# A change to a kernel

A Trainium2 kernel in raw Bass. Each change is traced through the code before it is run; then its result is given, and at the end why.

## The inputs

From the reference program:

~~~python
D_MODEL = 1024
BATCH = 1
SEQ = 256
DEPTH = 2
NORM_EPS = 1e-6
CONV_WIDTH = 4
DN_HEADS = 4
DN_HEAD_DIM = 128
DN_WIDTH = DN_HEADS * DN_HEAD_DIM
DN_CHUNK = 64
MB_HEADS = 4
MB_HEAD_DIM = 128
MB_WIDTH = MB_HEADS * MB_HEAD_DIM
MB_BLOCK = 256
MB_TOP_K = 3
MB_QUERY_BLOCK = 16
MB_SCALE = MB_HEAD_DIM ** -0.5
ROPE_THETA = 500000.0
ROPE_DIMS = MB_HEAD_DIM // 4
LRU_WIDTH = 512
LRU_GROUPS = 8
LRU_GROUP_DIM = LRU_WIDTH // LRU_GROUPS
LRU_C = 8.0
N_BRANCH = 3
FFN_HIDDEN = -(-8 * D_MODEL // (3 * 256)) * 256
IN_SPLIT_WIDTHS = (DN_WIDTH, DN_WIDTH, DN_WIDTH, DN_WIDTH, DN_HEADS, DN_HEADS,
                   MB_WIDTH, MB_WIDTH, MB_WIDTH, LRU_WIDTH, LRU_WIDTH, N_BRANCH * D_MODEL)
IN_COLS = sum(IN_SPLIT_WIDTHS)
kernel_name = 'hybrid_deltanet_moba_rglru_block'
~~~

The reference program's inputs, by name, type and shape:

~~~text
x: float32 [1, 256, 1024]
norm_mix: float32 [2, 1024]
w_in: float32 [2, 1024, 7688]
b_gate: float32 [2, 3072]
dn_conv: float32 [2, 4, 1536]
dn_a_log: float32 [2, 4]
dn_dt_bias: float32 [2, 4]
dn_norm: float32 [2, 128]
dn_out: float32 [2, 512, 1024]
mb_out: float32 [2, 512, 1024]
lru_conv_w: float32 [2, 4, 512]
lru_conv_b: float32 [2, 512]
lru_w_r: float32 [2, 8, 64, 64]
lru_b_r: float32 [2, 512]
lru_w_i: float32 [2, 8, 64, 64]
lru_b_i: float32 [2, 512]
lru_lambda: float32 [2, 512]
lru_out: float32 [2, 512, 1024]
w_o: float32 [2, 1024, 1024]
norm_ffn: float32 [2, 1024]
ffn_in: float32 [2, 1024, 5632]
ffn_down: float32 [2, 2816, 1024]
norm_final: float32 [1024]
~~~

## The kernel

This version passes the check below. Parts that the changes do not touch are left out, as marked.

~~~python
from contextlib import ExitStack
import numpy as np
import concourse.bass as bass
from concourse import mybir
F32 = mybir.dt.float32
F32R = mybir.dt.float32r
I32 = mybir.dt.int32
ALU = mybir.AluOpType
ACT = mybir.ActivationFunctionType
AX = mybir.AxisListType.X
P = 128
D = 1024
T = 256
L = 2
# ... lines 15 to 17 left out
TAPS = 4
EPS = 1e-6
FFN = 2816
KT = D // P
HALF = 1024
C_IN = 30
C_Y = 6
C_WO = 4
PAIRS = FFN // 256
C_FFN = 3 * PAIRS
CH = C_IN + C_Y + C_WO + C_FFN
NH = 2 * CH
FFN0 = C_IN + C_Y + C_WO
# ... lines 31 to 33 left out
MV0 = 26
CONVS, LX = (2, 3, 0, 1, 4, 5), (12, 13)
# ... lines 36 to 39 left out
TQ, TK, TV, TMQ, TMK, TMV, TLX, TLY, TZ, TG = 0, 4, 8, 12, 16, 20, 24, 28, 32, 36
NT = 60
OFF = {}
def _place(names):
    at = 0
    for name, n in names:
        OFF[name] = at
        at += n
    return at
NPAR = _place([("conv", 16 * TAPS), ("convb", 4), ("br", 4), ("bi", 4), ("lam", 4),
# ... lines 50 to 56 stand in the diff
NCON = _at
class Signal:
    def __init__(self, sem, name, known):
        self.sem, self.name = sem, name
        self.marks = known.get(name, {})
        self.n, self.new, self.layer = 0, {}, -1
    def up(self, step=None, layer=None):
        self.n += 1
        if step is not None:
            self.mark(step, layer)
        return self.sem, 1
    def mark(self, step, layer=None):
        self.new[self.layer if layer is None else layer, step] = self.n
    def at(self, layer, step):
# ... lines 71 to 77 stand in the diff
            return ctx.enter_context(nc.sbuf_tensor(name, shape, dt))
        def sem(name):
            return ctx.enter_context(nc.semaphore(name))
        raw = sb("raw", [P, RING, HALF])
        whi = sb("whi", [P, RING, HALF], F32R)
        wlo = sb("wlo", [P, RING, HALF], F32R)
        x = sb("x", [P, 2, D])
        ahi = sb("ahi", [P, KT, T], F32R)
        alo = sb("alo", [P, KT, T], F32R)
        proj = sb("proj", [P, NT, T])
# ... lines 88 to 96 stand in the diff
        Rm = sb("Rm", [P, 8, SUB])
        inv = sb("inv", [P, 8, P])
        attnT = sb("attnT", [P, 8, P])
        Vb = sb("Vb", [P, 8, HD])
        Kend = sb("Kend", [P, HEADS, HD])
        small = sb("small", [P, 308])
        wab = sb("wab", [P, KT, 16], F32R)
# ... lines 104 to 112 stand in the diff
        AC = Signal(sem("scalar_done"), "ac", known)
        PO = Signal(sem("gpsimd_done"), "po", known)
        signals = (PE, DV, AC, PO)
        block = ctx.enter_context(nc.Block())
        def c_(name, n=None, p=slice(0, P)):
            return con[p, CON[name]:CON[name] + n]
        def p_(name, i=0, n=1, p=slice(0, P)):
            return par[p, OFF[name] + i:OFF[name] + i + n]
        sm = {}
        at = 0
# ... lines 123 to 130 left out
        def tiles(t, n, p=slice(0, P)):
            return proj[p, t:t + n, :]
        def flat(ap):
            return ap.rearrange("p a b -> p (a b)")
# ... lines 135 to 140 left out
        def each(ap, n):
            return ap.unsqueeze(2).broadcast_to([ap.shape[0], ap.shape[1], n])
        ROT, AB, E1, NC, N01, CM, XM = 48, 44, 36, 40, 42, 44, 46
        SQJ, XS = 52, 36
        PR, PT, VTOK = 48, 54, 8
# ... lines 146 to 148 left out
        JUNK, FINAL, XW = 44, TZ, 8
        lower, upper = slice(0, 64), slice(64, 128)
        halves = ((0, lower), (1, upper))
        def b3(i, g):
            return bank[i][:, :].rearrange("p (g c) -> p g c", g=g)
# ... lines 154 to 164 left out
        TH, HID = 0, 4
# ... lines 166 to 179 left out
        def in_copied(c):
            if c in CONVS:
                return DV, ("conv", CONVS.index(c))
            if c in LX:
                return DV, ("xc", LX.index(c))
            return AC, ("in", c)
        def xt_of(kt):
            return bank[kt // 2][:, (kt % 2) * T:(kt % 2 + 1) * T]
        def landed(m):
            return loaded_raw[m % RING], 16 * (m // RING + 1)
        @block.sync
        def _(sp):
            def load(m):
# ... lines 193 to 203 stand in the diff
            sp.dma_start(con[:, :], consts).then_inc(loaded_con, 16)
            load(4)
            for l in range(L):
                if l:
                    sp.wait_ge(*AC.at(l - 1, ("in", 29)))
                    sp.wait_ge(*DV.at(l - 1, ("mixed", 3)))
                sp.dma_start(par[:, :], params[l]).then_inc(loaded_par, 16)
                for k in range(NH):
                    if l * NH + k + RING < NM:
                        load(l * NH + k + RING)
# ... lines 214 to 221 stand in the diff
        def _(pe):
            def products(dst, wcol, m, hi, lo, first, last):
                pe.matmul(dst, whi_of(m)[:, wcol], hi, start=first, stop=False, skip_group_check=True)
                pe.matmul(dst, whi_of(m)[:, wcol], lo, start=False, stop=False, skip_group_check=True)
                return pe.matmul(dst, wlo_of(m)[:, wcol], hi, start=False, stop=last, skip_group_check=True)
            def wait_split(l, k):
                pe.wait_ge(*DV.at("w", ("lo", l * NH + k)))
            def cols(j):
                return slice(j * P, (j + 1) * P)
            def by_output(l, k, dst, start_kt):
                for i in range(4):
                    kt = start_kt + i
# ... lines 234 to 237 left out
            def y_half(l, k, base):
                c = k // 2 - C_IN
                br = c % 3
                for i in range(2):
                    kt = (k % 2) * 2 + i
# ... lines 243 to 247 left out
            def by_tokens(l, k, hi, lo, first):
                m = l * NH + k
                for t in range(2):
                    tok = slice(t * P, (t + 1) * P)
# ... lines 252 to 257 left out
            def by_tokens_last(l, k, hi, lo, between):
                for t in range(2):
                    tok = slice(t * P, (t + 1) * P)
# ... lines 261 to 273 left out
            def gate_up_first(l, k, q, between):
                for t in range(2):
                    tok = slice(t * P, (t + 1) * P)
                    for h in range(2):
                        m = l * NH + k - 1 + h
                        for n in range(2):
                            kt, col = 2 * (q - 1 + h) + n, slice(n * 512, (n + 1) * 512)
                            pe.wait_ge(*DV.at(l, ("ffn", "lo", t, kt)))
# ... lines 282 to 295 left out
            def gate_up(l, k, j, q):
                m = l * NH + k
                for t in range(2):
                    tok = slice(t * P, (t + 1) * P)
# ... lines 300 to 302 left out
                    for n in range(2):
                        kt, col = 2 * q + n, slice(n * 512, (n + 1) * 512)
# ... lines 305 to 313 left out
                    PE.mark(("bulk", k))
            def turn_hidden(l, j):
                for t in range(2):
# ... lines 317 to 336 stand in the diff
                m, tok = l * NH + k, slice(t * P, (t + 1) * P)
                for n in range(2):
                    kt, col = 2 * q + n, slice(n * 512, (n + 1) * 512)
                    if k < 4:
                        pe.wait_ge(*DV.at(l, ("mix", "lo", t, kt)))
                    pe.matmul(dst, ahi[:, kt, tok], whi_of(m)[:, col], start=kt == 0, stop=False, skip_group_check=True)
                    pe.matmul(dst, ahi[:, kt, tok], wlo_of(m)[:, col], start=False, stop=False, skip_group_check=True)
# ... lines 344 to 367 left out
                    ins.then_inc(*PE.up(("bulk", k)))
                else:
                    PE.mark(("bulk", k))
# ... lines 371 to 391 stand in the diff
                    pe.wait_ge(*DV.at(l, "gcol"))
                    pe.wait_ge(*DV.at(l, ("zs", 1)))
                    for g in range(8):
# ... lines 395 to 408 left out
                if k == 15:
                    pe.wait_ge(*AC.at(l, "dif"))
                    for g in range(8):
                        h, m = divmod(g, 2)
                        tok = proj[:, TK + h, m * P:(m + 1) * P]
                        ins = exact(b3(4 + g // 4, 4)[:, g % 4, :], tok, tok)
                    ins.then_inc(*PE.up("kk"))
                if k == 21:
                    pe.wait_ge(*AC.at(l, "kend"))
                    for g in range(8):
                        h, m = divmod(g, 2)
# ... lines 420 to 426 stand in the diff
                        h, m = divmod(g, 2)
                        ins = turn(2, g, proj[:, TV + h, m * P:(m + 1) * P])
                    ins.then_inc(*PE.up("vT"))
# ... lines 430 to 453 left out
                if k == 31:
# ... lines 455 to 457 left out
                    for h in range(HEADS):
                        exact(b3(6, 4)[:, h, :], proj[:, TMQ + h, 0:P], proj[:, TMK + h, 0:P])
                        ins = exact(bank[2 + h // 2][:, (h % 2) * T:(h % 2 + 1) * T], proj[:, TMQ + h, P:T], proj[:, TMK + h, :])
                    ins.then_inc(*PE.up("scores"))
                if k == 35:
                    pe.wait_ge(*DV.at(l, "probs"))
# ... lines 464 to 470 stand in the diff
                    vt, pt = wide(VTOK, 4), wide(PT, 6)
                    for h in range(HEADS):
                        d0 = bank[2 + h // 2][:, (h % 2) * T:(h % 2) * T + P]
                        d1 = bank[2 + h // 2][:, (h % 2) * T + P:(h % 2 + 1) * T]
                        exact(d0, vt[:, h, :], pt[:, h, :])
                        exact(d1, vt[:, h, :], pt[:, 4 + 2 * h, :], True, False)
                        ins = exact(d1, vt[:, 4 + h, :], pt[:, 5 + 2 * h, :], False, True)
# ... lines 478 to 522 left out
                    for h in range(HEADS):
                        for m in range(2):
                            ins = turn(6, 2 * h + m, wide(OZ, 4)[:, 4 * m + h, :])
                    ins.then_inc(*PE.up("oT"))
# ... lines 527 to 536 stand in the diff
                        if k == 0:
                            z_tokens(l)
                        side(l, k)
                        continue
                    wait_split(l, k)
                    if MV0 <= k < MV0 + 4:
# ... lines 543 to 598 left out
        def _(act):
            def hi(m):
                act.wait_ge(*landed(m))
                if m >= RING:
                    act.wait_ge(*PE.at((m - RING) // NH, ("bulk", (m - RING) % NH)))
                act.copy(whi_of(m), raw_of(m)).then_inc(*AC.up(("hi", m), "w"))
            def square(l, t, c):
                act.activation(flat(tiles(JUNK + 4 * t + 2 * c, 2)), x[:, t, c * 512:(c + 1) * 512], ACT.Square,
                               accum_out=sm["s4"][:, 2 * t + c:2 * t + c + 1]).then_inc(*AC.up(("sq4", t, c)))
            def x_round(l, step, nidx, t, kts):
                tok = slice(t * P, (t + 1) * P)
                for kt in kts:
                    if kt % 2 == 0:
                        act.wait_ge(*PE.at(l, (step, "xT", t, kt // 2)))
                    act.activation(ahi[:, kt, tok], xt_of(kt)[:, tok], ACT.Copy,
# ... lines 614 to 624 stand in the diff
                hi(l * NH + AHEAD - 1 if l else 0)
                x_scaled(l, 0)
                x_round(l, "mix", 2 * l, 0, (0, 1))
                if l == 0:
                    hi(1)
                x_round(l, "mix", 2 * l, 0, (2, 3, 4, 5))
                if l == 0:
                    hi(2)
# ... lines 633 to 639 stand in the diff
                if l == 0:
                    hi(3)
                x_scaled(l, 1)
                x_round(l, "mix", 2 * l, 1, range(KT))
            def ffn_norm(l):
                for t in range(2):
                    x_round(l, "ffn", 2 * l + 1, t, range(KT))
                for t in range(2):
                    squares("ffn", t)
            def wab_hi(l):
                if l == 0:
                    act.wait_ge(loaded_ab, 16)
                act.copy(wab[:, :, 0:8], rab[:, l, :, :]).then_inc(*AC.up("wabh"))
# ... lines 653 to 655 left out
            def taps(l, k):
                if k in CONV_AT:
# ... lines 658 to 661 left out
                    for i in range(2):
                        act.activation(tmp[:, c % 2, i * T:(i + 1) * T], in_bank(CONVS[c])[:, i * T:(i + 1) * T], ACT.Copy,
                                       scale=p_("conv", TAPS * (2 * CONVS[c] + i) + 3)).then_inc(*AC.up(("tap", c)))
                if k in (AT[12] + 2, AT[13] + 2):
# ... lines 666 to 669 left out
                    for i in range(2):
                        t = 2 * (c - 12) + i
                        act.activation(proj[:, XC + t, :], in_bank(c)[:, i * T:(i + 1) * T], ACT.Identity, bias=p_("convb", t),
                                       scale=p_("conv", TAPS * (12 + t) + 3)).then_inc(*AC.up(("xtap", c - 12)))
            def side(l, k):
                if k == 0:
                    wab_hi(l)
                if k == 3:
                    act.wait_ge(loaded_par, l * 16 + 16)
                    act.activation(sm["anex"], p_("alog", 0, 4), ACT.Exp).then_inc(*AC.up("anex"))
                if k == 5:
                    act.wait_ge(*DV.at(l, "aabs"))
                    act.activation(sm["e"], sm["vabs"], ACT.Exp, scale=-1.0).then_inc(*AC.up())
                    act.activation(sm["bcol"], sm["bcol"], ACT.Tanh, scale=0.5).then_inc(*AC.up("aexp"))
                if k - 1 in CONV_AT:
                    c = CONV_AT.index(k - 1)
                    act.wait_ge(*DV.at(l, ("conv", c)))
                    act.activation(tmq[:, :], tmp[:, c % 2, :], ACT.Tanh, scale=0.5).then_inc(*AC.up(("tanh", c)))
                if k == 12:
                    act.wait_ge(*PE.at(l, "gbc"))
                    for g in range(8):
                        act.activation(wide(E1, 4)[:, g, :], b3(4 + g // 4, 4)[:, g % 4, :], ACT.Identity, bias=sm["gneg"][:, g:g + 1]).then_inc(*AC.up("dif"))
                    act.activation(sm["egc"], sm["gcol"], ACT.Exp).then_inc(*AC.up())
                if k == 13:
                    act.wait_ge(*PO.at(l, "causal"))
# ... lines 695 to 702 left out
                if k == 16:
                    act.wait_ge(*DV.at(l, "decay"))
                    for h in range(HEADS):
                        act.activation(Kend[:, h, :], b3(6 + h // 2, 4)[:, 2 * h % 4, :], ACT.Copy, scale=wide(E1, 4)[:, 2 * h, P - 1:P]).then_inc(*AC.up("kend"))
                if 20 <= k <= 29 and k % 2 == 0:
                    act.wait_ge(*PE.at(l, ("X", (k - 20) // 2)))
                    act.copy(mat(XM), b3(4, 8)).then_inc(*AC.up(("xcopy", (k - 20) // 2)))
                if k == 30:
                    act.wait_ge(*PE.at(l, "XN"))
                    act.copy(mat(XM)[upper, :, :], b3(4, 8)[upper, :, :]).then_inc(*AC.up("xn"))
# ... lines 713 to 719 stand in the diff
                        act.activation(Vb[:, g, :], b3(2 + g // 4, 4)[:, g % 4, :], ACT.Copy, scale=sm["vsc"][:, g:g + 1]).then_inc(*AC.up("vb"))
                if k in (AT[6] + 2, AT[7] + 2, AT[8] + 2, AT[9] + 2, AT[14] + 2, AT[15] + 2):
# ... lines 722 to 728 stand in the diff
                if k == 33:
                    act.wait_ge(*DV.at(l, "rowmax"))
                    pr = flat(tiles(PR, 6))
                    for g in range(8):
                        a, b = (g * P, g * P + P) if g < 4 else (512 + (g - 4) * T, 512 + (g - 3) * T)
                        act.activation(pr[:, a:b], pr[:, a:b], ACT.Exp, bias=sm["mx"][:, g:g + 1], scale=HD ** -0.5,
                                       accum_out=sm["rs"][:, g:g + 1]).then_inc(*AC.up())
                    AC.mark("exp")
                if k == 32:
                    act.wait_ge(*PE.at(l, ("vn", 0)))
                    act.copy(flat(tiles(VN0, 2)), bank[7][:, :]).then_inc(*AC.up(("vn", 0)))
                if k == 36:
                    act.wait_ge(*PE.at(l, "pT"))
                    for i in range(3):
                        act.copy(flat(tiles(PT + 2 * i, 2)), bank[(2, 3, 5)[i]][:, :]).then_inc(*AC.up("pcopy"))
                if k == 38:
                    act.wait_ge(*PE.at(l, "pv"))
                    for i in range(2):
                        act.copy(flat(bhi[:, 4 + 2 * i:6 + 2 * i, :]), bank[2 + i][:, :]).then_inc(*AC.up())
                    AC.mark("mbhi")
                if k == 4:
                    for t in range(2):
                        act.wait_ge(*PE.at(l, ("z", t)))
                        act.activation(flat(tiles(ZT + 2 * t, 2)), bank[4 + t][:, :], ACT.Tanh, scale=0.5).then_inc(*AC.up(("tz", t)))
                if k == 37:
                    act.wait_ge(*PE.at(l, ("vn", 1)))
                    act.copy(flat(tiles(VN1, 2)), bank[7][:, :]).then_inc(*AC.up(("vn", 1)))
                if k in (41, 43):
                    w, dst, bias = ("wi", TI, "bih") if k == 41 else ("wr", TR, "brh")
                    act.wait_ge(*PE.at(l, w))
                    for t in range(4):
                        act.activation(proj[:, dst + t, :], bank[2 + t // 2][:, (t % 2) * T:(t % 2 + 1) * T], ACT.Tanh,
                                       bias=sm[bias][:, t:t + 1], scale=0.5).then_inc(*AC.up())
# ... lines 762 to 770 left out
                if k == 44:
                    act.wait_ge(*AC.last())
                    for t in range(4):
                        act.activation(proj[:, A0 + t, :], proj[:, TR + t, :], ACT.Exp,
                                       bias=sm["sp4n"][:, t:t + 1], scale=sm["sp4n"][:, t:t + 1]).then_inc(*AC.up())
                if k == 45:
                    act.wait_ge(*AC.last())
                    for t in range(4):
                        act.activation(proj[:, TR + t, :], proj[:, TR + t, :], ACT.Tanh,
                                       bias=sm["sp2"][:, t:t + 1], scale=sm["sp2"][:, t:t + 1]).then_inc(*AC.up())
                    AC.mark("a0")
                if k == 43:
                    act.wait_ge(*PE.at(l, "oT"))
                    for i in range(2):
                        act.activation(flat(bhi[:, 2 * i:2 * i + 2, :]), bank[6 + i][:, :], ACT.Copy, scale=sm["nwh"]).then_inc(*AC.up(("dnhi", i)))
# ... lines 786 to 791 left out
                if k == 53:
                    act.wait_ge(*DV.at(l, "gelu_in"))
                    act.activation(tiles(TI, 4), tiles(TI, 4), ACT.Tanh, scale=float(np.sqrt(2 / np.pi))).then_inc(*AC.up("gelu_t"))
                if k == 56:
                    act.wait_ge(*DV.at(l, "lru_f"))
                    act.activation(bhi[:, 8:12, :], tiles(TI, 4), ACT.Copy, scale=0.25).then_inc(*AC.up("lruhi"))
                c = (k - 2) // 2
                if k % 2 == 0 and 18 <= c <= 29:
                    act.wait_ge(*PE.at(l, ("bulk", k - 1)))
                    for i in range(2):
                        t = 2 * c + i
                        act.activation(proj[:, t, :], in_bank(c)[:, i * T:(i + 1) * T], ACT.Tanh, bias=sm["bgh"][:, t - TG:t - TG + 1],
                                       scale=0.5).then_inc(*AC.up())
                    AC.mark(("in", c))
                if 66 <= k <= 72 and (k - 66) % 6 == 0:
                    for f in range(2):
                        i = 2 * ((k - 66) // 6) + f
                        act.wait_ge(*DV.at(l, ("mixf", i)))
                        act.activation(ahi[:, 2 * i:2 * i + 2, :], tiles(MIX + 2 * i, 2), ACT.Copy, scale=0.5).then_inc(*AC.up(("mixhi", i)))
                if k == 2 * FFN0:
                    ffn_norm(l)
                for j in range(PAIRS):
                    if k == 2 * FFN0 + ffn_done(j):
                        if j == 0:
                            act.wait_ge(*DV.at(l, "scales"))
                        for t in range(2):
                            act.wait_ge(*PE.at(l, ("gu", j, t)))
                            act.activation(proj[:, TH + 2 * (j % 2) + t, :], gu_bank(j, t)[:, 0:256], ACT.Tanh,
                                           scale=sm["hr"][:, t:t + 1]).then_inc(*AC.up(("ftanh", j, t)))
                    if k == 2 * FFN0 + ffn_turned(j):
                        act.wait_ge(*PE.at(l, ("hT", j)))
                        act.copy(flat(bhi[:, 2 * (j % 2):2 * (j % 2) + 2, :]), bank[3][:, :]).then_inc(*AC.up(("hidhi", j)))
            AC.layer = 0
            for l in range(L):
                AC.layer = l
                mix_norm(l)
                for k in range(NH):
                    if k == 2 * FFN0:
                        side(l, k)
                    taps(l, k)
                    if l * NH + k + AHEAD < NM and k != NH - 1:
                        hi(l * NH + k + AHEAD)
                    if k != 2 * FFN0:
# ... lines 835 to 847 stand in the diff
                ins.then_inc(*DV.up(name))
                return DV.n
            def settle(back=0):
                dv.wait_ge(*DV.last(back))
            def lo(m):
                dv.wait_ge(*AC.at("w", ("hi", m)))
# ... lines 854 to 868 left out
                step(dv.tensor_tensor(wab[:, :, 8:16], rab[:, l, :, :], wab[:, :, 0:8], ALU.subtract), "wab")
# ... lines 870 to 888 left out
            def conv(l, srcs, dsts, ws, done):
                for s in (1, 2, 3):
                    for i in range(2):
                        if s > 1:
                            settle(1)
                        step(dv.scalar_tensor_tensor(out=dsts[i][:, s:T], in0=srcs[i][:, 0:T - s], scalar=par[:, ws[i] + 3 - s:ws[i] + 4 - s],
                                                     in1=dsts[i][:, s:T], op0=ALU.mult, op1=ALU.add), done)
            def x_add(l, step_name, k, t, c):
                dv.wait_ge(*PE.at(l - 1 if step_name == "mix" else l, ("acc", k, t, c)))
                cols = slice(c * 512, (c + 1) * 512)
                step(dv.tensor_tensor(x[:, t, cols], bank[4 + 2 * t + c][:, :], x[:, t, cols], ALU.add), (step_name, "x", t, c))
            def x_split(l, name, nidx, t, kts):
                tok = slice(t * P, (t + 1) * P)
                for kt in kts:
                    if kt % 2 == 0:
                        dv.wait_ge(*AC.at(l, (name, "hi", t, kt // 2)))
# ... lines 905 to 932 stand in the diff
                        x_add(l, "mix", NH - 1, t, c)
                add(0, 0)
                add(0, 1)
                root(l, 0)
# ... lines 937 to 944 left out
                x_split(l, "mix", 2 * l, 0, (2, 3, 4, 5))
                if l == 0:
                    lo(2)
                x_split(l, "mix", 2 * l, 0, (6, 7))
                root(l, 1)
                x_scaled(l, 1)
# ... lines 951 to 976 stand in the diff
            def side(l, k):
                if k == 0:
                    wab_lo(l)
                if k == 5:
                    dv.wait_ge(loaded_par, l * 16 + 16)
                    step(dv.tensor_scalar(sm["v"][:, 0:4], p_("lam", 0, 4), -1.0, None, ALU.mult))
                    step(dv.tensor_scalar(sm["brh"], p_("br", 0, 4), 0.5, None, ALU.mult))
                    step(dv.tensor_scalar(sm["bih"], p_("bi", 0, 4), 0.5, None, ALU.mult))
                    step(dv.tensor_scalar(sm["bgh"], p_("bg", 0, 24), 0.5, None, ALU.mult))
# ... lines 986 to 1000 stand in the diff
                    step(dv.tensor_tensor(sm["vabs"], sm["v"], sm["s"], ALU.max), "aabs")
                if k == 7:
                    dv.wait_ge(*AC.at(l, "aexp"))
# ... lines 1004 to 1060 left out
                    step(dv.tensor_tensor(Rm[:, :, :], over(c_("eye", SUB), 8), Rm[:, :, :], ALU.subtract))
# ... lines 1062 to 1131 left out
                    step(dv.tensor_tensor(r, r, over(c_("cos", 256, slice(0, 32)), 4), ALU.mult))
# ... lines 1133 to 1135 left out
                    step(dv.tensor_tensor(s, s, over(c_("sin", 256, slice(0, 32)), 4), ALU.mult), ("cossin", k == 25))
# ... lines 1137 to 1140 left out
                if k == 32:
                    dv.wait_ge(*PE.at(l, "scores"))
                    pr = flat(tiles(PR, 6))
                    p0 = pr[:, 0:512].rearrange("p (h k) -> p h k", h=4)
                    step(dv.tensor_tensor(p0, b3(6, 4), over(c_("causal", 128), 4), ALU.add))
# ... lines 1146 to 1149 left out
                        step(dv.tensor_tensor(p1[:, :, P:T], s1[:, :, P:T], over(c_("causal", 128), 2), ALU.add), "masked")
                if k == 33:
                    pr = flat(tiles(PR, 6))
# ... lines 1153 to 1158 left out
                if k == 34:
# ... lines 1160 to 1162 left out
                    pr = flat(tiles(PR, 6))
# ... lines 1164 to 1241 left out
                for j in range(PAIRS):
                    if k == 2 * FFN0 + ffn_done(j):
                        for t in range(2):
# ... lines 1245 to 1248 left out
                            step(dv.scalar_tensor_tensor(out=proj[:, HID + 2 * (j % 2) + t, :], in0=th, scalar=sm["s2r"][:, t:t + 1],
                                                         in1=gu_bank(j, t)[:, 256:512], op0=ALU.mult, op1=ALU.mult), ("hid", j, t))
                    if k == 2 * FFN0 + ffn_turned(j):
                        b = slice(2 * (j % 2), 2 * (j % 2) + 2)
                        dv.wait_ge(*AC.at(l, ("hidhi", j)))
                        step(dv.tensor_tensor(flat(blo[:, b, :]), bank[3][:, :], flat(bhi[:, b, :]).bitcast(F32), ALU.subtract), ("hidden", j))
            HSM = UU
# ... lines 1256 to 1263 stand in the diff
                mix_update(l)
                for k in range(NH):
                    if k == 2 * FFN0 + 2:
                        rnorm(l, "ffn")
                        settle()
                        step(dv.tensor_scalar(sm["hr"], sm["nr"], 0.5, None, ALU.mult))
# ... lines 1270 to 1273 left out
                    for m in ((k - 1, k) if k == 2 * FFN0 else (k,)):
                        if l * NH + m + AHEAD < NM:
                            lo(l * NH + m + AHEAD)
            DV.layer = L
            last_update()
        @block.gpsimd
        def _(po):
            for l in range(L):
# ... lines 1282 to 1287 stand in the diff
def _constants():
    con = np.zeros((P, NCON), np.float32)
    def put(name, a):
# ... lines 1291 to 1297 stand in the diff
    cos, sin = np.cos(ang).astype(np.float32), np.sin(ang).astype(np.float32)
    put("cos", np.concatenate([cos, cos], 0))
    put("sin", np.concatenate([-sin, sin], 0))
    put("tri", (q[:, None] <= q[None, :]).astype(np.float32))
    i = np.arange(P)[:, None] % SUB
    j = np.arange(SUB)[None, :]
# ... lines 1304 to 1309 left out
def kernel(x, norm_mix, w_in, b_gate, dn_conv, dn_a_log, dn_dt_bias, dn_norm, dn_out, mb_out,
# ... lines 1311 to 1314 left out
    A = np.asarray
# ... lines 1316 to 1336 left out
    def put(name, a):
        par[:, :a.shape[1], OFF[name]:OFF[name] + a.shape[2]] = a
# ... lines 1339 to 1354 left out
                par[:, 64 * g:64 * g + 64, OFF[name] + P * t + 64 * g:OFF[name] + P * t + 64 * g + 64] = w[:, t, g]
    nm, nf = tiled(norm_mix, KT), tiled(norm_ffn, KT)
    norms = np.concatenate([w[l] for l in range(L) for w in (nm, nf)], 1)
    final = np.broadcast_to(A(norm_final)[None, :], (P, D))
# ... lines 1359 to 1366 stand in the diff
        nc = bacc.Bacc("TRN2", target_bir_lowering=False, num_devices=1)
        args = [nc.dram_tensor(n, a.shape, mybir.dt.from_np(a.dtype), kind="ExternalInput").ap() for n, a in arrays.items()]
        o = nc.dram_tensor("out_dram", (P, 2, D), F32, kind="ExternalOutput").ap()
        known = build(nc, *args, o, known)
    r = run_bass_kernel_spmd(nc, [arrays], core_ids=[0])
    y = np.asarray(r.results[0]["out_dram"])
    return np.ascontiguousarray(y.transpose(1, 0, 2)).reshape(1, T, D)
~~~

## The check

Each version is built for the chip and then run in the instruction-level simulator with its race detector on. The run must end, and the outputs must be finite and agree with the reference within bounds. A version can fail by a data race, a semaphore race, a deadlock, NaN or inf, wrong values, a read of memory that it has not written, or a refusal by the build. The simulator fills memory that was never written with NaN and refuses most reads of bytes that still belong to an earlier tile.

## Change 1, to the kernel above

~~~diff
--- before.py
+++ after.py
@@ -50,7 +50,7 @@
                ("dnorm", 1), ("bg", 24), ("alog", 4), ("dtb", 4), ("wr", 512), ("wi", 512)])
 CON = {}
 _at = 0
-for _n, _k in [("causal", 128), ("fold", 8), ("cos", 256), ("sin", 256), ("tri", 128), ("eye", 64),
+for _n, _k in [("causal", 128), ("cos", 256), ("sin", 256), ("tri", 128), ("eye", 64),
                ("up1", 64), ("up2", 64), ("up4", 64), ("up8", 64), ("up16", 64), ("up32", 64)]:
     CON[_n] = _at
     _at += _k
@@ -71,7 +71,7 @@
         return self.sem, self.marks.get((layer, step), 1)
     def last(self, back=0):
         return self.sem, self.n - back
-def build(nc, wstream, params, consts, norms, final, x_in, ident_in, ab_in, out, known):
+def build(nc, wstream, params, consts, final, x_in, unit_in, ab_in, out, known):
     ctx = ExitStack()
     with ctx:
         def sb(name, shape, dt=F32):
@@ -88,9 +88,9 @@
         bhi = sb("bhi", [P, 12, T], F32R)
         blo = sb("blo", [P, 12, T], F32R)
         con = sb("con", [P, NCON])
-        ident = sb("ident", [P, P])
+        unit = sb("unit", [P, P + 2 * L * KT])
+        ident, nrm = unit[:, 0:P], unit[:, P:P + 2 * L * KT]
         par = sb("par", [P, NPAR])
-        nrm = sb("nrm", [P, 2 * L * KT])
         tmp = sb("tmp", [P, 2, 2 * T])
         tmq = sb("tmq", [P, 2 * T])
         Tm = sb("Tm", [P, 8, SUB])
@@ -104,9 +104,9 @@
         rab = sb("rab", [P, L, KT, 8])
         bank = [ctx.enter_context(nc.psum_tensor(f"bank{i}", [P, 512], F32)) for i in range(8)]
         loaded_raw = [sem(f"loaded_raw{i}") for i in range(RING)]
-        loaded_x = [sem(f"loaded_x{i}") for i in range(2)]
-        loaded_final, loaded_ident = sem("loaded_final"), sem("loaded_ident")
-        loaded_con, loaded_nrm, loaded_par, loaded_ab = (sem(n) for n in ("loaded_con", "loaded_nrm", "loaded_par", "loaded_ab"))
+        loaded_x = [sem(f"loaded_x{i}") for i in range(3)]
+        loaded_final, loaded_unit = sem("loaded_final"), sem("loaded_unit")
+        loaded_con, loaded_par, loaded_ab = (sem(n) for n in ("loaded_con", "loaded_par", "loaded_ab"))
         stored = sem("stored")
         PE = Signal(sem("tensor_done"), "pe", known)
         DV = Signal(sem("vector_done"), "dv", known)
@@ -193,11 +193,11 @@
                 if m >= RING:
                     sp.wait_ge(*DV.at("w", ("lo", m - RING)))
                 sp.dma_start(raw_of(m), wstream[m // 2, :, (m % 2) * HALF:(m % 2 + 1) * HALF]).then_inc(loaded_raw[m % RING], 16)
-            sp.dma_start(x[:, 0, :], x_in[:, 0, :]).then_inc(loaded_x[0], 16)
-            sp.dma_start(ident[:, :], ident_in).then_inc(loaded_ident, 16)
-            sp.dma_start(nrm[:, :], norms).then_inc(loaded_nrm, 16)
+            for c in range(2):
+                sp.dma_start(x[:, 0, c * 512:(c + 1) * 512], x_in[:, 0, c * 512:(c + 1) * 512]).then_inc(loaded_x[c], 16)
             load(0)
-            sp.dma_start(x[:, 1, :], x_in[:, 1, :]).then_inc(loaded_x[1], 16)
+            sp.dma_start(unit[:, :], unit_in).then_inc(loaded_unit, 16)
+            sp.dma_start(x[:, 1, :], x_in[:, 1, :]).then_inc(loaded_x[2], 16)
             for m in range(1, 4):
                 load(m)
             sp.dma_start(rab[:, :, :, :], ab_in).then_inc(loaded_ab, 16)
@@ -214,8 +214,11 @@
                     if l == L - 1 and k == 2 * FFN0:
                         sp.wait_ge(*DV.at(l, ("mixed", 3)))
                         sp.dma_start(flat(tiles(FINAL, 4)), final).then_inc(loaded_final, 16)
-            for t, c in ((0, 0), (1, 0), (1, 1), (0, 1)):
-                sp.wait_ge(*(DV.at(L, ("out", t)) if c else AC.at(L, ("out", t))))
+            for t, c in ((0, 0), (0, 1), (1, 1), (1, 0)):
+                if t and c:
+                    sp.wait_ge(*DV.at(L, "out"))
+                else:
+                    sp.wait_ge(*AC.at(L, ("out", t, c)))
                 sp.dma_start(out[:, t, c * 512:(c + 1) * 512], x[:, t, c * 512:(c + 1) * 512]).then_inc(stored, 16)
             sp.wait_ge(stored, 64)
         @block.tensor
@@ -317,20 +320,20 @@
                     pe.wait_ge(*DV.at(l, ("hid", j, t)))
                     for f in range(2):
                         ins = pe.transpose(bank[3][:, f * T + t * P:f * T + (t + 1) * P],
-                                           proj[:, HID + 2 * (j % 2) + t, f * P:(f + 1) * P], ident[:, :])
+                                           proj[:, HID + 2 * (j % 2) + t, f * P:(f + 1) * P], ident)
                 ins.then_inc(*PE.up(("hT", j)))
             def x_transpose(l, step, t):
                 for c in range(2):
                     if step == "ffn":
                         pe.wait_ge(*DV.at(l, ("ffn", "x", t, c)))
                     elif c == 0:
+                        pe.wait_ge(*DV.at(l, ("xs", t)))
+                    else:
                         pe.wait_ge(*AC.at(l, ("xs", t)))
-                    else:
-                        pe.wait_ge(*DV.at(l, ("xs", t)))
                     for kt in range(4 * c, 4 * c + 4):
                         col = slice(kt * P, (kt + 1) * P)
                         src = x[:, t, col] if step == "ffn" else flat(tiles(XS + 4 * t, 4))[:, col]
-                        ins = pe.transpose(xt_of(kt)[:, t * P:(t + 1) * P], src, ident[:, :])
+                        ins = pe.transpose(xt_of(kt)[:, t * P:(t + 1) * P], src, ident)
                         if kt % 2:
                             ins.then_inc(*PE.up((step, "xT", t, kt // 2)))
             def token_half(l, k, q, t, dst):
@@ -371,21 +374,19 @@
             def exact(dst, lhsT, rhs, start=True, stop=True):
                 return pe.matmul(dst, lhsT, rhs, start=start, stop=stop, skip_group_check=True)
             def turn(b, j, src):
-                return pe.transpose(b3(b + j // 4, 4)[:, j % 4, :], src, ident[:, :])
+                return pe.transpose(b3(b + j // 4, 4)[:, j % 4, :], src, ident)
             def side(l, k):
                 if k == 3:
                     pe.wait_ge(*DV.at(l, "wab"))
-                    for kt in range(KT):
-                        pe.matmul(bank[3][0:16, 0:T], wab[:, kt, :], ahi[:, kt, :], start=kt == 0, stop=False, skip_group_check=True)
-                        ins = pe.matmul(bank[3][0:8, 0:T], wab[:, kt, 0:8], alo[:, kt, :], start=False, stop=kt == KT - 1, skip_group_check=True)
+                    for t in range(2):
+                        tok = slice(t * P, (t + 1) * P)
+                        for kt in range(KT):
+                            pe.matmul(bank[3][:, 16 * t:16 * t + 16], ahi[:, kt, tok], wab[:, kt, :], start=kt == 0, stop=False, skip_group_check=True)
+                            ins = pe.matmul(bank[3][:, 16 * t:16 * t + 8], alo[:, kt, tok], wab[:, kt, 0:8], start=False, stop=kt == KT - 1,
+                                            skip_group_check=True)
                     ins.then_inc(*PE.up("ab"))
-                if k == 4:
+                if k == 10:
                     pe.wait_ge(loaded_con, 16)
-                    pe.wait_ge(*DV.at(l, "abrows"))
-                    for m in range(2):
-                        ins = exact(bank[3][:, T + 8 * m:T + 8 * m + 8], proj[0:16, AB, m * P:(m + 1) * P], c_("fold", 8, slice(0, 16)))
-                    ins.then_inc(*PE.up("abT"))
-                if k == 10:
                     pe.wait_ge(*DV.at(l, "grow"))
                     exact(bank[3][:, 0:8], c_("tri", P), sm["g"]).then_inc(*PE.up("gcum"))
                 if k == 11:
@@ -420,7 +421,7 @@
                         tok = slice(m * P, (m + 1) * P)
                         ins = exact(b3(6 + g // 4, 4)[:, g % 4, :], proj[:, TK + h, tok], proj[:, TQ + h, tok])
                     ins.then_inc(*PE.up("qk"))
-                if k == 28:
+                if k == 29:
                     pe.wait_ge(*AC.at(l, "ssq"))
                     pe.wait_ge(*DV.at(l, ("silu", 5)))
                     for g in range(8):
@@ -464,7 +465,7 @@
                     pe.wait_ge(*AC.at(l, "state"))
                     pr = flat(tiles(PR, 6))
                     for g in range(12):
-                        ins = pe.transpose(b3((2, 3, 5)[g // 4], 4)[:, g % 4, :], pr[:, g * P:(g + 1) * P], ident[:, :])
+                        ins = pe.transpose(b3((2, 3, 5)[g // 4], 4)[:, g % 4, :], pr[:, g * P:(g + 1) * P], ident)
                     ins.then_inc(*PE.up("pT"))
                 if k == 37:
                     pe.wait_ge(*AC.at(l, "pcopy"))
@@ -527,10 +528,15 @@
             pe.wait_ge(*DV.at(0, "zeros"))
             for i in range(6):
                 exact(bank[7][:, :], tmp[:, 0, 0:P], tmp[:, 0, :])
-            pe.wait_ge(loaded_ident, 16)
+            pe.wait_ge(loaded_unit, 16)
             for l in range(L):
                 PE.layer = l
+                if l:
+                    for i in range(6):
+                        exact(bank[3][:, 0:P], ident, ident)
                 x_transpose(l, "mix", 0)
+                for i in range(2):
+                    exact(bank[4][:, 0:P], ident, ident)
                 for k in range(NH):
                     c, half = divmod(k, 2)
                     if k < 4:
@@ -614,11 +620,11 @@
                                    scale=nrm[:, nidx * KT + kt:nidx * KT + kt + 1]).then_inc(*AC.up((step, "hi", t, kt // 2)))
             def x_scaled(l, t):
                 act.wait_ge(*DV.at(l, ("mix", "nr", t)))
-                act.activation(flat(tiles(XS + 4 * t, 2)), x[:, t, 0:512], ACT.Copy, scale=sm["nr"][:, t:t + 1]).then_inc(*AC.up(("xs", t)))
+                act.activation(flat(tiles(XS + 4 * t + 2, 2)), x[:, t, 512:D], ACT.Copy, scale=sm["nr"][:, t:t + 1]).then_inc(*AC.up(("xs", t)))
             def mix_norm(l):
                 for c in range(2):
                     if l == 0:
-                        act.wait_ge(loaded_x[0], 16)
+                        act.wait_ge(loaded_x[c], 16)
                     else:
                         act.wait_ge(*DV.at(l, ("mix", "x", 0, c)))
                     square(l, 0, c)
@@ -633,7 +639,7 @@
                 x_round(l, "mix", 2 * l, 0, (6, 7))
                 for c in range(2):
                     if l == 0:
-                        act.wait_ge(loaded_x[1], 16)
+                        act.wait_ge(loaded_x[2], 16)
                     else:
                         act.wait_ge(*DV.at(l, ("mix", "x", 1, c)))
                     square(l, 1, c)
@@ -713,7 +719,7 @@
                 if k == 33:
                     act.wait_ge(*PE.at(l, "state"))
                     act.copy(flat(tiles(S1, 2)), bank[5][:, :]).then_inc(*AC.up("state"))
-                if k == 29:
+                if k == 30:
                     act.wait_ge(*PE.at(l, "vT"))
                     act.wait_ge(*DV.at(l, "vsc"))
                     for g in range(8):
@@ -722,7 +728,7 @@
                     c = CHUNK[k // 2 - 1]
                     act.wait_ge(*PE.at(l, ("bulk", k - 1)))
                     act.copy(flat(tiles(2 * c, 2)), in_bank(c)[:, :]).then_inc(*AC.up(("in", c)))
-                if k == MV0 + 4:
+                if k == MV0 + 5:
                     for t in range(2):
                         act.wait_ge(*PE.at(l, ("mv", t)))
                         act.copy(flat(tiles(VTOK + 2 * t, 2)), bank[6 + t][:, :]).then_inc(*AC.up(("mv", t)))
@@ -835,13 +841,20 @@
                         side(l, k)
             AC.layer = L
             for t in range(2):
-                for c in (range(2), (1, 0))[t]:
+                for c in range(2):
                     act.wait_ge(*DV.at(L, ("mix", "x", t, c)))
                     square(L, t, c)
-                act.wait_ge(*DV.at(L, ("mix", "nr", t)))
-                act.wait_ge(*DV.at(L, ("xw", t)))
-                act.activation(x[:, t, 0:512], flat(tiles(XW + 2 * t, 2)), ACT.Copy,
-                               scale=sm["nr"][:, t:t + 1]).then_inc(*AC.up(("out", t)))
+            def scaled_out(t, c):
+                act.activation(x[:, t, c * 512:(c + 1) * 512], flat(tiles(XW + 4 * t + 2 * c, 2)), ACT.Copy,
+                               scale=sm["nr"][:, t:t + 1]).then_inc(*AC.up(("out", t, c)))
+            act.wait_ge(*DV.at(L, ("mix", "nr", 0)))
+            act.wait_ge(*DV.at(L, "xw"))
+            scaled_out(0, 0)
+            act.wait_ge(*PO.at(L, ("xw", 0, 1)))
+            scaled_out(0, 1)
+            act.wait_ge(*DV.at(L, ("mix", "nr", 1)))
+            act.wait_ge(*PO.at(L, ("xw", 1, 0)))
+            scaled_out(1, 0)
         @block.vector
         def _(dv):
             def step(ins, name=None):
@@ -905,28 +918,37 @@
                     step(dv.scalar_tensor_tensor(out=alo[:, kt, tok], in0=xt_of(kt)[:, tok], scalar=nrm[:, nidx * KT + kt:nidx * KT + kt + 1],
                                                  in1=ahi[:, kt, tok].bitcast(F32), op0=ALU.mult, op1=ALU.subtract), (name, "lo", t, kt))
             def ffn_update(l):
-                for t in range(2):
-                    for c in range(2):
-                        x_add(l, "ffn", 2 * FFN0 - 1, t, c)
-                    x_split(l, "ffn", 2 * l + 1, t, range(KT))
-            def root(l, t, order=(0, 1)):
+                x_add(l, "ffn", 2 * FFN0 - 1, 0, 0)
+                x_add(l, "ffn", 2 * FFN0 - 1, 0, 1)
+                x_split(l, "ffn", 2 * l + 1, 0, (0, 1))
+                x_add(l, "ffn", 2 * FFN0 - 1, 1, 0)
+                x_add(l, "ffn", 2 * FFN0 - 1, 1, 1)
+                x_split(l, "ffn", 2 * l + 1, 0, range(2, KT))
+                x_split(l, "ffn", 2 * l + 1, 1, range(KT))
+            def root_first(l, t):
                 y, w, u = (sm[n][:, t:t + 1] for n in ("nr", "wn", "un"))
-                a, b = (sm["s4"][:, 2 * t + c:2 * t + c + 1] for c in order)
-                dv.wait_ge(*AC.at(l, ("sq4", t, order[0])))
+                a, b = (sm["s4"][:, 2 * t + c:2 * t + c + 1] for c in range(2))
+                dv.wait_ge(*AC.at(l, ("sq4", t, 0)))
                 step(dv.tensor_scalar(u, a, 1.0 / D, EPS, ALU.mult, ALU.add))
                 settle()
-                dv.wait_ge(*AC.at(l, ("sq4", t, order[1])))
+                dv.wait_ge(*AC.at(l, ("sq4", t, 1)))
                 step(dv.scalar_tensor_tensor(out=w, in0=b, scalar=1.0 / D, in1=u, op0=ALU.mult, op1=ALU.add))
                 settle()
                 step(dv.tensor_scalar(y.bitcast(I32), w.bitcast(I32), -0.5, float(0x5F3759DF), ALU.mult, ALU.add))
-                for three in (3.0, 12.0, 768.0):
-                    settle()
-                    step(dv.scalar_tensor_tensor(out=u, in0=y, scalar=w, in1=y, op0=ALU.mult, op1=ALU.mult))
-                    settle()
-                    step(dv.scalar_tensor_tensor(out=y, in0=u, scalar=-three, in1=y, op0=ALU.add, op1=ALU.mult), ("mix", "nr", t))
+                root_step(l, t, 3.0)
+            def root_step(l, t, three):
+                y, w, u = (sm[n][:, t:t + 1] for n in ("nr", "wn", "un"))
+                settle()
+                step(dv.scalar_tensor_tensor(out=u, in0=y, scalar=w, in1=y, op0=ALU.mult, op1=ALU.mult))
+                settle()
+                step(dv.scalar_tensor_tensor(out=y, in0=u, scalar=-three, in1=y, op0=ALU.add, op1=ALU.mult), ("mix", "nr", t))
+            def root(l, t):
+                root_first(l, t)
+                root_step(l, t, 12.0)
+                root_step(l, t, 768.0)
             def x_scaled(l, t):
                 settle()
-                step(dv.tensor_scalar(flat(tiles(XS + 4 * t + 2, 2)), x[:, t, 512:D], sm["nr"][:, t:t + 1], None, ALU.mult), ("xs", t))
+                step(dv.tensor_scalar(flat(tiles(XS + 4 * t, 2)), x[:, t, 0:512], sm["nr"][:, t:t + 1], None, ALU.mult), ("xs", t))
             def mix_update(l):
                 def add(t, c):
                     if l:
@@ -951,26 +973,21 @@
                 lo(l * NH + AHEAD - 1)
                 x_split(l, "mix", 2 * l, 1, range(KT))
             def last_update():
-                def weigh(t):
-                    step(dv.tensor_tensor(flat(tiles(XW + 2 * t, 2)), x[:, t, 0:512], flat(tiles(FINAL, 4))[:, 0:512], ALU.mult), ("xw", t))
-                def weighed(t):
-                    dv.wait_ge(*DV.at(L, ("mix", "nr", t)))
-                    step(dv.scalar_tensor_tensor(out=x[:, t, 512:D], in0=x[:, t, 512:D], scalar=sm["nr"][:, t:t + 1],
-                                                 in1=flat(tiles(FINAL, 4))[:, 512:D], op0=ALU.mult, op1=ALU.mult), ("out", t))
                 dv.wait_ge(loaded_final, 16)
                 step(dv.tensor_scalar(tiles(FINAL, 4), tiles(FINAL, 4), ROOT, None, ALU.mult), "final")
                 x_add(L, "mix", NH - 1, 0, 0)
                 x_add(L, "mix", NH - 1, 0, 1)
                 dv.wait_ge(*DV.at(L, ("mix", "x", 0, 0)))
-                weigh(0)
-                root(L, 0)
+                step(dv.tensor_tensor(flat(tiles(XW, 2)), x[:, 0, 0:512], flat(tiles(FINAL, 4))[:, 0:512], ALU.mult), "xw")
+                root_first(L, 0)
+                x_add(L, "mix", NH - 1, 1, 0)
                 x_add(L, "mix", NH - 1, 1, 1)
-                x_add(L, "mix", NH - 1, 1, 0)
+                root_step(L, 0, 12.0)
+                root_step(L, 0, 768.0)
+                root(L, 1)
                 settle()
-                weigh(1)
-                root(L, 1, (1, 0))
-                weighed(1)
-                weighed(0)
+                step(dv.scalar_tensor_tensor(out=x[:, 1, 512:D], in0=x[:, 1, 512:D], scalar=sm["nr"][:, 1:2],
+                                             in1=flat(tiles(FINAL, 4))[:, 512:D], op0=ALU.mult, op1=ALU.mult), "out")
             def rnorm(l, name):
                 dv.wait_ge(*AC.at(l, (name, "sq", 1)))
                 rsqrt(l, sm["ss"], sm["nr"], 2, 1.0 / D, EPS, (name, "nr"))
@@ -986,15 +1003,18 @@
                     step(dv.tensor_scalar(sm["nwh"], p_("dnorm"), 0.5, None, ALU.mult))
                     dv.wait_ge(*AC.at(l, "anex"))
                     step(dv.tensor_scalar(sm["anex"], sm["anex"], -1.0, None, ALU.mult))
-                if k == 4:
+                if k == 5:
                     dv.wait_ge(*PE.at(l, "ab"))
-                    step(dv.tensor_copy(proj[0:16, AB, :], bank[3][0:16, 0:T]), "abrows")
-                if k == 5:
-                    dv.wait_ge(*PE.at(l, "abT"))
-                    ab = bank[3][:, T:T + 16].rearrange("p (m j h) -> p j h m", m=2, j=2)
+                    ab = bank[3][:, 0:32].rearrange("p (m i j h) -> p i j h m", m=2, i=2, j=2)
                     az, bz = (a.rearrange("p (h m) -> p h m", m=2) for a in (sm["v"][:, 4:12], sm["bcol"]))
-                    step(dv.tensor_copy(bz, ab[:, 1]))
-                    step(dv.tensor_tensor(az, ab[:, 0], each(p_("dtb", 0, 4), 2), ALU.add))
+                    step(dv.tensor_copy(az, ab[:, 1, 0]))
+                    step(dv.tensor_copy(bz, ab[:, 1, 1]))
+                    settle(1)
+                    step(dv.tensor_tensor(az, ab[:, 0, 0], az, ALU.add))
+                    settle(1)
+                    step(dv.tensor_tensor(bz, ab[:, 0, 1], bz, ALU.add))
+                    settle(1)
+                    step(dv.tensor_tensor(az, az, each(p_("dtb", 0, 4), 2), ALU.add))
                     settle()
                     step(dv.tensor_scalar(sm["s"], sm["v"], -1.0, None, ALU.mult))
                     settle()
@@ -1256,8 +1276,8 @@
             DV.layer = 0
             step(dv.memset(tmp[:, 0, :], 0.0), "zeros")
             step(dv.memset(inv[upper, :, 0:SUB], 0.0))
-            dv.wait_ge(loaded_nrm, 16)
-            mixw = nrm[:, :].rearrange("p (l s k) -> p l s k", l=L, s=2)[:, :, 0, :]
+            dv.wait_ge(loaded_unit, 16)
+            mixw = nrm.rearrange("p (l s k) -> p l s k", l=L, s=2)[:, :, 0, :]
             step(dv.tensor_scalar(mixw, mixw, ROOT, None, ALU.mult), "norms")
             for l in range(L):
                 DV.layer = l
@@ -1282,6 +1302,12 @@
                 PO.layer = l
                 po.wait_ge(*AC.at(l, "dif"))
                 po.affine_select(wide(E1, 4), wide(E1, 4), [[0, 8], [1, P]], ALU.is_ge, -1e4, base=0, channel_multiplier=-1).then_inc(*PO.up("causal"))
+            PO.layer = L
+            po.wait_ge(*DV.at(L, "final"))
+            for t, c in ((0, 1), (1, 0)):
+                cols = slice(c * 512, (c + 1) * 512)
+                po.wait_ge(*DV.at(L, ("mix", "x", t, c)))
+                po.tensor_tensor(flat(tiles(XW + 4 * t + 2 * c, 2)), x[:, t, cols], flat(tiles(FINAL, 4))[:, cols], ALU.mult).then_inc(*PO.up(("xw", t, c)))
         return {s.name: s.new for s in signals}
 def _columns(w):
     return np.concatenate([w[:, :, 0:1536], w[:, :, 2056:4616], w[:, :, 1536:2048], w[:, :, 4616:]], axis=2)
@@ -1291,7 +1317,6 @@
         con[:a.shape[0], CON[name]:CON[name] + a.shape[1]] = a
     q = np.arange(P)
     put("causal", np.where(q[None, :] <= q[:, None], 0.0, -1e30).astype(np.float32))
-    put("fold", np.tile(np.eye(8, dtype=np.float32), (2, 1)))
     half = HD // 8
     inv = (np.float32(500000.0) ** (-np.arange(half, dtype=np.float32) / np.float32(half))).astype(np.float32)
     ang = (np.arange(T, dtype=np.float32)[None, :] * inv[:, None]).astype(np.float32)
@@ -1359,8 +1384,8 @@
     ab = win[:, :, 2048:2056].reshape(L, KT, P, 8).transpose(2, 0, 1, 3)
     xs = A(x).reshape(2, P, D).transpose(1, 0, 2)
     arrays = {"stream_dram": stream, "params_dram": par, "consts_dram": _constants(),
-              "norms_dram": np.ascontiguousarray(norms), "final_dram": np.ascontiguousarray(final),
-              "x_dram": np.ascontiguousarray(xs), "ident_dram": np.eye(P, dtype=np.float32),
+              "final_dram": np.ascontiguousarray(final),
+              "x_dram": np.ascontiguousarray(xs), "unit_dram": np.concatenate([np.eye(P, dtype=np.float32), norms], 1),
               "ab_dram": np.ascontiguousarray(ab)}
     known = {}
     for _ in range(3):
~~~

### Trace

1. Hunks in order.
- `CON`: "fold" goes; `NCON` shrinks by 8.
- `build`: `norms` and `ident_in` merge into `unit_in`.
- SBUF: `unit` is 128+32 columns, with `ident` and `nrm` as views.
- Semaphores: three `loaded_x`, one `loaded_unit`.
- SP loads x[0] in halves and stores out in a new order.
- PE: `ident` views; `x_transpose` swaps its DV/AC waits; "ab" is token-major in bank 3; "abT" removed; vT moves 28→29; warm-up matmuls into banks 3 and 4.
- ACT: `x_scaled` takes the upper half; `loaded_x` indices; vb moves 29→30; mv copy MV0+4→MV0+5; new tail.
- DV: `ffn_update` order, `root` split, `x_scaled` on the lower half, new `last_update`, new "ab" reading.
- GpSimd: two multiplies in the tail. Host arrays follow.

2. Merged tile. The `arrays` order is stream, params, consts, final, x, unit, ab, matching `build`. `unit_dram` concatenates a 128x128 eye and `norms`, 2·2·8 = 32 columns, 160 in all. PE waits `loaded_unit` 16 before its first ident use, and DV waits it before scaling `mixw`. DV writes within columns 128 to 159 while PE reads 0 to 127: disjoint. ACT's first `nrm` read follows PE "xT", which now follows DV ("xs",0), a later DV count than "norms". Ordered.

3. x loads. ACT waits `loaded_x[c]` for t=0 and `loaded_x[2]` for t=1. Does DV read x[:,0,0:512] without a wait? It runs `root` first, which waits both `sq4` marks, and ACT issued those after both loads. At t=1 the same chain holds. Each semaphore has one DMA, so 16 is unambiguous.

4. `x_scaled` swap. DV writes XS+4t (36,37 / 40,41) and ACT XS+4t+2 (38,39 / 42,43). PE c=0 reads the first 512 columns and waits DV; c=1 waits ACT. Pairing is right. For "mix" at t=1, DV's xs mark follows every t=0 `x_split`, so bank reuse stays ordered.

5. "ab". For t=0, `ahi[:, kt, tok]` gives 128 rows by 16 columns at 0; t=1 uses 16 to 31. Does the second start damage the first group? The Trainium skill's PSUM page says a start clears the bank's written bits, not its data; group t=0 has finished by then, so its sums stay. Within a group, columns 0-7 gather hi·hi and lo·hi, columns 8-15 hi·lo. The view (m i j h) = 2·2·2·4 = 32 matches. PE waits "wab", after all DV mix splits in bank 3.

6. DV at k=5. az copy is n, bz copy n+1. `settle(1)` reaches n, so the az add may read az. The next `settle(1)` reaches n+1, freeing bz; the third reaches the az add, before the dtb add. The final `settle()` covers all. Each add has at most one PSUM input. ACT reads `bcol` only after "aabs". The con wait moves to k=10, ahead of "tri"; the printed `eye` and `cos` reads come in later stages, but their preceding waits are left out.

7. Warm-ups. At l=1 bank 3 was last read for "hidden"; the down product needs that hidden tile, so PE is past those reads, though its wait lines are left out. Bank 4 at l=1 held acc(0,0); `x_transpose(1,"mix",0)` waits DV xs(0), which follows `add(0,0)`. At l=0 nothing printed reads bank 4 yet. Later users start groups after these matmuls in PE order.

8. vT at 29, vb at 30, mv copy at 31. ACT writes VTOK tiles 8-11, the TV tiles vT reads; ACT has waited PE "vT" in iteration 30 before the mv copy. "scores" at k=31 writes banks 2, 3 and 6, which vb and mv read; the waits, lines 455 to 457, are left out. A wait by mark name would follow the moved instruction. No printed ACT iteration 31 line waits on scores, so no cycle shows.

9. `ffn_update`. x_add(1,0) and x_add(1,1) now precede `x_split(0, 2..7)`. PE `x_transpose(l,"ffn",1)` waits only ("ffn","x",1,c), and writes banks 0 to 3, columns P to 2P of each half. Can that meet DV or ACT reading t=0 columns of the same bank? Bytes are disjoint, but the PSUM page says different addresses in one bank and quadrant still collide. Earlier all t=0 splits stood before the add, closing it. What remains is PE's own program: `gate_up_first` for t=0 waits ("ffn","lo",0,kt) for kt = 2(q-1+h)+n, that is kt 0..3 for q=1, covering banks 0 and 1 if `between` follows it. Banks 2 and 3 (kt 4..7) show no printed wait. The remaining DV work is four 128-element reads, while PE has kt=3 products of 512 columns and four transposes before touching bank 2, so a real overlap is unlikely. The call and placement of `between` are left out; this stays open.

10. Deadlock in `ffn_update`? x_split(0,(0,1)) needs ACT hi(0,0), PE xT(0), DV x(0,0) and x(0,1), all issued before. x_add(1) needs acc(1), which belongs to chunk 2·FFN0-1, ahead of the gate products. No cycle.

11. Tail. DV: final, adds for t=0, "xw" into tiles 8,9, root_first(0), adds for t=1, remaining roots. ACT squares (1,c) wait adds that, of ACT's tail marks, need only sq4(0,·). The "nr" mark is overwritten to the 768 step, so scaled_out waits the finished value. GpSimd waits "final" and x(t,c), writes tiles 10,11 and 12,13 in SBUF; ACT overwrites x[0,1] and x[1,0] only after those PO marks. DV overwrites x[1,1] after sq4(1,1). The four stores each wait the matching writer; stored reaches 64.

12. Weighing: values, marks and tail order hold. The riskiest access is the ffn t=1 transpose into banks 2 and 3 beside t=0 reads. Disjoint bytes, the `lo` waits on kt 0..3 and the distance on PE make a report unlikely, without a printed line that excludes it. The forecast is a pass, with a bank conflict as the main alternative.

Verdict before the run: it passes the check (chance of passing: 64 in 100).

### Result

The version failed with a data race.

~~~text
PsumBankConflict: PSUM bank conflict (core 0): PE WRITE(bank1) and the earlier Activation READ(bank1) both use PSUM bank 1, partitions 0-31, and nothing orders them: the earlier instruction is Activation instruction #264 and engine PE is only synchronized with Activation instructions through #262.
Prior Instruction I-7671 : ACT Activation out=[dt.float32r@ahi_set+768:[[2048, 128], [1, 128]]] in=[dt.float32@bank1_set+256:[[512, 128], [1, 128]], 0, dt.float32@unit_set+139:[[160, 128], [1, 1]], 0] func=ActivationFunctionType.Copy  update:S[scalar_done]++1
Current Instruction I-2938 :  PE Matmult out=[dt.float32@bank1_set+128:[[512, 128], [1, 128]]] in=[dt.float32@unit_set:[[160, 128], [1, 128]], dt.float32@x_set+1280:[[2048, 128], [1, 128]]] start_tensor_calc=True stop_tensor_calc=True is_transpose=True tile_size=(128, 128) tile_position=(0, 0) 
~~~

## Trying a fix

Step 9 found it, conditionally for bank 1. PE I-2938 transposes t=1, kt=2 (x offset 1280); ACT #264, I-7671, reads t=0, kt=3 (unit column 139). The moved `x_add` pair orders PE only through #262, kt=1. Waiting per bank in `x_transpose` on t=0's `lo` keeps the new DV order.

~~~diff
--- before.py
+++ after.py
@@ -333,4 +333,6 @@
                     for kt in range(4 * c, 4 * c + 4):
                         col = slice(kt * P, (kt + 1) * P)
+                        if step == "ffn" and t and kt % 2 == 0:
+                            pe.wait_ge(*DV.at(l, ("ffn", "lo", 0, kt + 1)))
                         src = x[:, t, col] if step == "ffn" else flat(tiles(XS + 4 * t, 4))[:, col]
                         ins = pe.transpose(xt_of(kt)[:, t * P:(t + 1) * P], src, ident)
~~~

Each t=1 pair now waits for DV's second t=0 split of its bank, which itself waited for both ACT reads, so all four banks are covered in both layers. Those splits need only t=0 transposes and accumulators that PE must finish before x(1,c) anyway, so no cycle appears. The mix transposes already follow every t=0 split. What remains is a hidden fault in layer 1 or the new tail, which this run may not have reached. Chance of passing: 84 in 100.

The patched version passed the check.

The run confirms that the added waits clear the reported conflict and expose no further fault; the patched version was not run on a chip. It cures the fault and keeps the moved adds. It gives up t=1 transposes into a bank whose t=0 reads are unfinished; the wait at `kt` 0 repeats what ("ffn", "x", 1, c) implies. The forecast's "need only t=0 transposes and accumulators" omits ACT's ("hi", 0, ...) marks, which those splits also await. Of the t=0 transposes, the ACT marks behind ("ffn", "x", 1, c) imply only the first pair, `kt` 0 and 1. That the others precede the new waits on PE rests on the calls of `x_transpose`, which are left out; that no deadlock follows is shown by the passing run.

## Why change 1 failed

Two engines on one PSUM bank and quadrant need an order even at disjoint columns; the message and the Trainium skill's PSUM page both rest on this. Before the change, DV reached both t=1 adds after every t=0 split, so PE's waits on their marks covered all t=0 reads. The page reports wrong reads and error 1004 on overlap, so a chip is exposed; whether they overlap there is not run.

The trace in hindsight. Step 9 found the hazard and then discounted it by timing, though it left the point open. It cited the rule that "different addresses in one bank and quadrant still collide", yet concluded "a real overlap is unlikely", using the distance of four 128-element reads. The question is whether a wait orders the pair, not how long the work takes.

It also credited banks 0 and 1 to the `lo` waits on kt 0..3 "if `between` follows it". The conflict was in bank 1, and a passed wait on `lo` kt=2 would have ordered PE after both of ACT's t=0 reads there. So the transposes ran before that wait. The marks that they do wait on, followed back through DV in the printed `ffn_update`, reach no later than `("hi", 0, 0)`. That covers bank 0 alone.

Step 12 then dropped the condition on `between`: it counted the `lo` waits on kt 0..3 as if they stood ahead of the transposes, and it named banks 2 and 3 alone as the risk. It ranked an access without an order below a pass.

To carry over. When instructions on one engine are reordered, take each mark another engine waits on and list which earlier waits it no longer implies; two engines left unordered on one PSUM bank and quadrant is a fault even at disjoint columns, and estimated timing does not close it.
